# A change to a kernel

A Trainium2 kernel in raw Bass. Each change is traced through the code before it is run; then its result is given, and at the end why.

## The inputs

From the reference program:

~~~python
D_MODEL = 1024
BATCH = 1
SEQ = 256
DEPTH = 2
GRID_W = 64
CTX_LEN = 256
N_MIXERS = 3
D_FF = 4 * D_MODEL
DEEPNORM_ALPHA = (2 * DEPTH) ** 0.25
DEEPNORM_BETA = (8 * DEPTH) ** -0.25
LN_EPS = 1e-5
RMS_EPS = 1e-6
GLA_HEADS = 4
GLA_DK = D_MODEL // 2
GLA_DV = D_MODEL
GLA_HK = GLA_DK // GLA_HEADS
GLA_HV = GLA_DV // GLA_HEADS
GLA_RANK = 16
GLA_GATE_NORM = 16.0
GLA_CHUNK = 64
GLA_IN = 2 * GLA_DK + 2 * GLA_DV + 2 * GLA_RANK
SSD_DI = 2 * D_MODEL
SSD_HEADDIM = 64
SSD_HEADS = SSD_DI // SSD_HEADDIM
SSD_GROUPS = 8
SSD_REP = SSD_HEADS // SSD_GROUPS
SSD_STATE = 128
SSD_CONV = 5
SSD_CHUNK = 64
SSD_GN = SSD_GROUPS * SSD_STATE
SSD_CONV_DIM = SSD_DI + 2 * SSD_GN
SSD_IN = SSD_DI + SSD_CONV_DIM + 2 * SSD_HEADS
HY_ORDER = 2
HY_SHORT = 3
HY_EMB = 33
HY_FW = 64
HY_DECAY_TARGET = 1e-2
HY_FAST_DECAY = 0.3
HY_SLOW_DECAY = 1.5
HY_FILTER_GAIN = 0.05
HEAD_DIM = 64
ROPE_BASE = 10000.0
EPS = 1e-6
NEG_INF = -1e30
Q_BLOCK = 128
NA_HEADS = 8
NA_WIN_R = 8
NA_WIN_C = 16
def setup_inputs(seed=0):
    out = dict(first_inputs(seed))
    for name, value in second_inputs(seed + 1).items():
        if name != "x":
            out[name + "_2"] = value
    return out
def setup_inputs(seed=0):
    import zlib
    import numpy as np
    out = dict(_drawn_inputs(seed))
    spreads = {}
    factors = {'gla_b_a2': 5.122,
     'gla_norm': 8.0,
     'ssd_conv_b': 8.0,
     'ssd_d': 8.0,
     'ssd_norm': 8.0,
     'na_rpb_2': 8.0,
     'na_q_g_2': 8.0,
     'na_k_g_2': 8.0,
     'mla_cq_g_2': 8.0,
     'mla_ckv_g_2': 6.794,
     'mla_q_g_2': 8.0,
     'mla_k_g_2': 8.0,
     'diff_q_g_2': 8.0,
     'diff_k_g_2': 8.0,
     'diff_lk1_2': 5.045,
     'diff_lq2_2': 8.0,
     'diff_lk2_2': 3.063,
     'diff_subln_g_2': 3.768}
    for name, (base, spread) in spreads.items():
        noise = np.random.default_rng([zlib.crc32(name.encode()), seed]).standard_normal(out[name].shape)
        drawn = base * np.exp(spread * noise) if base else spread * noise
        out[name] = __import__('jax').numpy.asarray(drawn.astype(out[name].dtype))
    for name, factor in factors.items():
        out[name] = (out[name] * factor).astype(out[name].dtype)
    return out
~~~

## The kernel

This version passes the check below. Parts that the changes do not touch are left out, as marked.

~~~python
import math
from contextlib import ExitStack, contextmanager, nullcontext
import concourse.bass as bass
from concourse import mybir
from concourse.alu_op_type import AluOpType as ALU
F32 = mybir.dt.float32
F32R = mybir.dt.float32r
U8 = mybir.dt.uint8
ACT = mybir.ActivationFunctionType
AX_X = mybir.AxisListType.X
P = 128
D = 1024
KD = D // P
NCTX = 256
NLAT = 256
T = NCTX + NLAT
TT = T // P
CTX, LAT, ALL = (0, NCTX), (NCTX, T), (0, T)
ROW = 64
NCH = T // ROW
DEPTH = 2
ALPHA = (2 * DEPTH) ** 0.25
# ... lines 23 to 25 left out
GH, GDK, GDV = 4, 128, 256
GRANK = 16
GATE_NORM = 16.0
SG, SREP, SHD, SN = 8, 4, 64, 128
SH = SG * SREP
# ... lines 31 to 36 left out
MQK, MNOPE, MROPE = 96, 64, 32
# ... lines 38 to 44 left out
FIRST = 3
# ... lines 46 to 50 left out
AM = 2 * SLOT // P
# ... lines 52 to 58 left out
class Build:
    def __init__(self, nc, dram, ctx):
        self.nc, self.dram, self.ctx = nc, dram, ctx
# ... lines 62 to 75 left out
        self.phases = {}
# ... lines 77 to 81 left out
    def sem(self, name):
        name = SHARED.get(name, name)
        if name not in self.sems:
            self.sems[name] = self.ctx.enter_context(self.nc.semaphore(name))
            self.total[name] = self.base[name] = 0
        return self.sems[name]
    def tick(self, name, by=1):
        sem = self.sem(name)
        self.total[SHARED.get(name, name)] += by * self.times
        return sem
    def nth(self, name, n):
        self.sem(name)
        return self.base[SHARED.get(name, name)] + n
# ... lines 95 to 105 left out
    def plan(self, phase, sources, ends, engine, low=None, banks=BANKS):
        first, t0 = len(self.slots), len(self.tiles)
        for n, (src, kt, w) in enumerate(sources):
# ... lines 109 to 124 left out
                self.release.append(("product_done", len(self.tiles)))
# ... lines 126 to 130 left out
        self.phases[phase] = (first, len(sources), t0, len(self.tiles) - t0)
# ... lines 132 to 137 left out
        self.phases[phase] = (len(self.slots), 0, g, 1)
# ... lines 139 to 144 left out
    def stream(self, sp, phase, ahead=False):
# ... lines 146 to 163 left out
    def round_weights(self, act, upto):
        upto = min(upto, len(self.slots) - 1)
        for n in range(self.next_split["act"], upto + 1):
            if self.slots[n][3]:
                if self.round_nth[n] > RING:
                    name, count = self.split_release[self.round_nth[n] - 1 - RING]
                    act.wait_ge(self.sem(name), count)
                act.wait_ge(*self.weights_in(n))
                act.activation(self.part(self.whi_r, n), self.slot(n), ACT.Copy)\
                    .then_inc(self.tick("weights_rounded"), 1)
        self.next_split["act"] = max(self.next_split["act"], upto + 1)
    def split_weights(self, engine, name, upto):
        upto = min(upto, len(self.slots) - 1)
        for n in range(self.next_split[name], upto + 1):
            if self.slots[n][3] == name:
                engine.wait_ge(self.sem("weights_rounded"), self.round_nth[n])
                engine.tensor_tensor(self.part(self.wlo_r, n), self.slot(n), self.part(self.whi, n), ALU.subtract)\
                    .then_inc(self.tick(f"weights_split_{name}"), 1)
        self.next_split[name] = max(self.next_split[name], upto + 1)
# ... lines 183 to 200 left out
    def evacuated(self, g):
        _, engine, nth = self.tiles[g]
        return self.sem(f"evacuated_{engine}"), nth + 1
# ... lines 204 to 210 left out
    def product(self, pe, g, out_of, pairs, first=True, last=True, frees=True):
        if first:
            self.wait_bank(pe, g)
        for i, (l, r) in enumerate(pairs):
            ins = pe.matmul(out_of(self.bank(g)), l, r, start=first and i == 0, stop=last and i == len(pairs) - 1,
                            skip_group_check=not (first and last))
        if last:
# ... lines 218 to 228 stand in the diff
                xh, xl = self.input((a, e))(k)
                for i, (l, r) in enumerate(((hi, xh), (hi, xl), (lo, xh))):
                    ins = pe.matmul(self.bank(g + j)[:, a:e], l, r, start=k == 0 and i == 0, stop=k == KD - 1 and i == 2,
                                    skip_group_check=True)
                if k == KD - 1:
                    ins.then_inc(self.tick("product_done"), 1)
# ... lines 235 to 249 left out
    def products(self, pe, phase, j, cols, parts):
        s0, _, t0, _ = self.phases[phase]
        pe.wait_ge(*self.weights_split(s0 + j))
        self.product(pe, t0 + j, lambda x: x[:, cols[0]:cols[1]], self.passes(s0 + j, slice(0, P), parts))
    def products_by_token(self, pe, phase, s, parts):
        s0, _, t0, _ = self.phases[phase]
# ... lines 256 to 261 left out
    def first_products_by_token(self, pe, phase):
        s0, _, t0, _ = self.phases[phase]
# ... lines 264 to 276 left out
    def sb(self, stack, name, shape, dt=F32):
        self.names[name] = self.names.get(name, -1) + 1
        if self.names[name]:
            name += f"_{self.names[name]}"
        return stack.enter_context(self.nc.sbuf_tensor(name, shape, dt))
# ... lines 282 to 287 left out
        b.psum = ctx.enter_context(nc.psum_tensor("psum", [P, 8, 512], F32))
# ... lines 289 to 292 left out
        b.H1 = b.sb(ctx, "h1", [P, KD, T])
        b.H2 = b.sb(ctx, "h2", [P, KD, T])
        b.ident = b.sb(ctx, "ident", [P, P])
# ... lines 296 to 298 left out
        b.cols = b.sb(ctx, "cols", [P, 5, P])
        b.eps = b.sb(ctx, "eps", [P, 2])
        b.mod1 = b.sb(ctx, "mod1", [P, DEPTH, 48, 2])
# ... lines 302 to 343 left out
    def feature_major(phase, w, engine="act", low="pool", banks=BANKS):
# ... lines 345 to 380 left out
        gate = tiles(d["w_in_2"][l][:, a:a + D], KD)
# ... lines 382 to 403 left out
def ada_step(b, pe, phase, i, bank, own=False):
    s0, _, t0, _ = b.phases[phase]
# ... lines 406 to 409 left out
    for q in range(4):
# ... lines 411 to 413 left out
        ins = pe.matmul(b.psum[32 * q:32 * q + 32, bank, :], b.ada_c[:, blk, k, :],
                        b.slot(n)[:, 0, q % 2 * 512:(q % 2 + 1) * 512], start=k == 0, stop=k == KD - 1,
                        skip_group_check=True)
# ... lines 417 to 422 left out
    before = ADA_ROUND[phase] + r
    act.wait_ge(b.sem("product_done"), g + 1)
# ... lines 425 to 430 left out
        ins = pe.transpose(b.psum[:, bank, t * P:(t + 1) * P], b.ada_flat[:, t * P:(t + 1) * P], b.ident[:])
# ... lines 432 to 434 left out
def ada_finish(b, engine, r, src):
# ... lines 436 to 439 left out
    bias = b.cols[:, where[0], where[1] + m0:where[1] + m0 + AM].rearrange("p (q t) -> p q t", q=4)
    engine.tensor_tensor(mod[:, m0:m0 + AM, :].rearrange("p (q t) v -> p q t v", q=4), src,
                         bias.unsqueeze(3).broadcast_to([P, 4, 4, 2]), ALU.add).then_inc(b.tick("vectors_biased"), 1)
    engine.wait_ge(b.sem("vectors_biased"), b.all("vectors_biased"))
    for m in (m0, m0 + KD):
        v = mod[:, m:m + KD, :]
        vec = m // KD % (3 if blk else 6)
        if vec in ((1,) if blk else (1, 4)):
            engine.tensor_scalar(v, v, 1.0, None, ALU.add).then_inc(b.tick("vectors_shifted"), 1)
            if blk:
                engine.wait_ge(b.sem("vectors_shifted"), b.all("vectors_shifted"))
                l = m // (3 * KD)
                gain = b.cols[:, C_NORMG[0], C_NORMG[1] + l * KD:C_NORMG[1] + (l + 1) * KD]
                engine.tensor_tensor(v, v, gain.unsqueeze(2).broadcast_to([P, KD, 2]), ALU.mult)
        elif not blk and vec in (2, 5):
            engine.tensor_scalar(v, v, 1.0 / ALPHA, None, ALU.mult)
class VectorSums:
    def __init__(self, b, ring, accs, vectors, banks, late=None):
        self.b, self.ring, self.accs, self.vectors = b, ring, accs, vectors
        self.late, self.late_from = late if late else (None, len(vectors) * KD)
        self.SUM, self.TURNED = banks
# ... lines 461 to 517 left out
        src = self.b.psum[:, self.TURNED, :].rearrange("p (t v h w) -> p h t v w", t=4, v=2, h=2)
# ... lines 519 to 538 left out
        bias = b.cols[:, where[0], at:at + KD].rearrange("p (h t) -> p h t", h=2).unsqueeze(3).broadcast_to([P, 2, KD // 2, 2])
# ... lines 540 to 559 left out
        self.b, self.tok, self.rows, self.crow, self.room = b, tok, rows, crow, room
# ... lines 561 to 640 left out
        for name, dst in (("c_snake", b.snake), ("c_ones", b.ones), ("c_half_ones", b.half_ones)):
# ... lines 642 to 691 left out
        dve.wait_ge(b.sem("vectors_shifted"), b.all("vectors_shifted"))
def input_parts(b, st, raw=None):
# ... lines 694 to 707 left out
        ins = dve.tensor_scalar(b.raw[:, k % 2, a:e], b.H1[:, k, a:e], b.mod1[:, l, sc + k, v:v + 1],
                                b.mod1[:, l, sh + k, v:v + 1], ALU.mult, ALU.add)
# ... lines 710 to 718 left out
def residual(b, dve, l, gate, seg, g, m, rate=None):
    b.split_weights(dve, "dve", b.last_slot(g) + AHEAD)
    dve.wait_ge(b.sem("product_done"), g + 1)
    src = b.bank(g)
    if rate is not None:
        src, (a, e) = rate[1], seg
# ... lines 725 to 731 left out
        ins = dve.scalar_tensor_tensor(b.H1[:, m, a:e], src[:, a:e], b.mod1[:, l, gate * KD + m, v:v + 1],
                                       b.H1[:, m, a:e], ALU.mult, ALU.add)
    ins.then_inc(b.reads_out(g), 1)
class LayerSums:
    SHIFT, SUM, SQUARES = 4, 5, 6
    RING = 4
    def __init__(self, b, st, l, gate, seg, g0, late, rate=None, sq=None, acc=None):
        self.b, self.l, self.gate, self.seg, self.g0, self.late = b, l, gate, seg, g0, late
# ... lines 740 to 769 left out
        pe.wait_ge(b.sem("tile_squared"), b.nth("tile_squared", KD))
        add(self.SQUARES, self.sq[:, (KD - 1) % self.RING, :], False)
    def scalar(self, act, m):
# ... lines 773 to 780 left out
        act.activation(self.sq[:, m % self.RING, :], self.tile(m), ACT.Square).then_inc(b.tick("tile_squared"), 1)
    def vector(self, dve, beside=None):
# ... lines 783 to 791 left out
        def add_square(m):
            if m >= 2:
                dve.wait_ge(b.sem("squares_summed"), b.nth("squares_summed", m - 1))
            dve.wait_ge(b.sem("tile_squared"), b.nth("tile_squared", m + 1))
            dve.tensor_tensor(self.acc[:, 1, :], self.sq[:, 0, :] if m == 1 else self.acc[:, 1, :], self.sq[:, m % self.RING, :],
                              ALU.add).then_inc(b.tick("squares_summed"), 1)
        for m in range(KD):
# ... lines 799 to 813 left out
            if beside:
                beside(m)
def layer_affine(b, act, l, i, seg, k):
# ... lines 817 to 823 stand in the diff
    MEAN, SUM, SQUARES, RATE = 4, 5, 6, 7
    parts = [(v, x) for v, x in enumerate((LAT, CTX)) if seg == ALL or v == 0]
    w0 = (2 * l + i) * KD
    st = ExitStack()
    with st:
        stat = b.sb(st, "ln_stat", [P, 3, TT])
# ... lines 830 to 834 left out
        def wide(c):
            return b.cols[:, c[0], c[1] + w0:c[1] + w0 + KD].unsqueeze(2).broadcast_to([P, KD, 2])
        def tile(k):
            return b.H1[:, k, a:e]
# ... lines 839 to 844 stand in the diff
                    b.load(sp, q0 + FIRST - 1 + RAW)
            @block.tensor
            def _(pe):
                def spread(bank, row):
                    for t in range(nt):
                        ins = pe.matmul(b.psum[:, bank, t * P:(t + 1) * P], stat[:, row, t:t + 1].broadcast_to([P, P]), b.ident[:],
                                        start=t == 0, stop=t == nt - 1, skip_group_check=True)
                    return ins
                pe.wait_ge(b.sem("mean_ready"), b.nth("mean_ready", 1))
                spread(MEAN, 0).then_inc(b.tick("mean_spread"), 1)
                pe.wait_ge(b.sem("rates_ready"), b.nth("rates_ready", 1))
                spread(RATE, 2).then_inc(b.tick("rate_spread"), 1)
# ... lines 857 to 859 left out
                else:
                    for k in range(KD):
# ... lines 862 to 867 left out
                        ins.then_inc(b.tick("square_added"), 1)
            @block.scalar
            def _(act):
# ... lines 871 to 873 left out
                act.activation(stat[:, 2, 0:nt], stat[:, 2, 0:nt], ACT.Sqrt, bias=b.eps[:, 0:1])\
                    .then_inc(b.tick("deviation_ready"), 1)
# ... lines 876 to 878 left out
                for k in range(KD):
                    act.wait_ge(b.sem("scaled"), b.nth("scaled", k + 1))
                    if follow:
                        raw_free(b, act, k)
                        for v, (c, d) in parts:
                            ins = act.activation(b.raw[:, k % 2, c:d], b.H1[:, k, c:d], ACT.Identity,
                                                 bias=gains[:, 1, k, v:v + 1], scale=gains[:, 0, k, v:v + 1])
# ... lines 886 to 891 left out
                            act.wait_ge(b.sem("square_added"), b.nth("square_added", k - 1))
# ... lines 893 to 900 left out
                    dve.tensor_tensor(tile(k), tile(k), b.psum[:, RATE, 0:n], ALU.mult).then_inc(b.tick("scaled"), 1)
# ... lines 902 to 908 left out
                dve.wait_ge(b.sem("deviation_ready"), b.nth("deviation_ready", 1))
# ... lines 910 to 915 left out
                dve.wait_ge(b.sem("rate_spread"), b.nth("rate_spread", 1))
# ... lines 917 to 927 left out
            def _(pool):
                if follow:
                    sh, sc = (0, KD) if follow[1] == 0 else (3 * KD, 4 * KD)
                    pool.wait_ge(b.sem("vectors_shifted"), b.all("vectors_shifted"))
# ... lines 932 to 938 left out
def finish_layer(b, l, seg, dst):
# ... lines 940 to 942 left out
    st = ExitStack()
    with st:
        second = l == 0
# ... lines 946 to 960 left out
        hid_lo_r, hid_hi_r = hid_lo[:].bitcast(F32R), hid_hi[:].bitcast(F32R)
# ... lines 962 to 968 stand in the diff
            SUMS = {(0, 10): 0, (0, HT + 3): 1, (0, HT + 10): 2, (1, 2): 3, (1, 10): 4, (1, HT): 5, (1, HT + 11): 6}
            TURNS = {(0, 11): 0, (0, HT + 4): 1, (0, HT + 11): 2, (1, 3): 3, (1, 11): 4, (1, HT + 2): 5, (1, HT + 13): 6}
            @block.sync
# ... lines 972 to 981 stand in the diff
                            b.load(sp, ups[i][0] + j + AHEAD + RAW)
                            vectors.load(sp, min(i * 2 * HT + j + 2, 6 * KD - 1))
                    b.stream(sp, f"ffn{l}_up{i}")
                    if second and i == 0:
# ... lines 986 to 995 left out
            @block.tensor
# ... lines 997 to 1003 stand in the diff
                        ins = pe.transpose(b.psum[:, 4 + k % 4, t * P:(t + 1) * P], tok[:, t, k], b.ident[:])
                    ins.then_inc(b.tick("tile_turned"), 1)
                for i in range(2):
                    for j in range(0 if i else FIRST, HT):
# ... lines 1008 to 1016 left out
                        if not second and i == 0 and j == KD + 5:
                            pe.wait_ge(b.sem("norm_added"), b.nth("norm_added", KD))
                            pe.matmul(b.psum[:, 7, 0:NCTX], b.ones[:], context_rate[:], start=True, stop=True)\
                                .then_inc(b.tick("square_added"), 1)
                    s0, count, t0, _ = downs[i]
# ... lines 1022 to 1039 left out
                    act.wait_ge(b.sem("squared"), b.nth("squared", i * HT + j + 1))
# ... lines 1041 to 1055 left out
                        act.wait_ge(b.sem("square_added"), b.nth("square_added", 1))
# ... lines 1057 to 1060 left out
                        act.wait_ge(b.sem("scaled"), b.nth("scaled", k + 1))
# ... lines 1062 to 1072 left out
                        act.wait_ge(b.sem("product_done"), g + 1)
# ... lines 1074 to 1102 left out
            def _(dve):
# ... lines 1104 to 1118 left out
                        dve.wait_ge(b.sem("deviation_ready"), b.nth("deviation_ready", 1))
                        dve.reciprocal(context_rate[:], context_rate[:]).then_inc(b.tick("rates_ready"), 1)
                        dve.wait_ge(b.sem("rates_ready"), b.nth("rates_ready", 1))
# ... lines 1122 to 1131 left out
                for i in range(2):
                    for j in range(HT):
# ... lines 1134 to 1136 left out
                        dve.tensor_tensor(hid[:, j % NH, :], hid[:, j % NH, :], hid[:, j % NH, :], ALU.mult)\
                            .then_inc(b.tick("squared"), 1)
# ... lines 1139 to 1157 left out
def gla_layer(b):
    st = ExitStack()
    with st:
        qk = b.sb(st, "gla_qk", [P, GH, 2, T])
        v = b.sb(st, "gla_v", [P, TT, D])
        gate = b.sb(st, "gla_gate", [P, KD, T])
        cum = b.sb(st, "gla_cum", [P, 2, GH, T])
        qT, kT = qk[:, :, 0, :], qk[:, :, 1, :]
        stat = b.sb(st, "gla_stat", [P, GH, TT])
        oT = qk[:].rearrange("p h a t -> p (h a) t")
        room = [x[:].rearrange(s) for x, s in ((qk, "p h a t -> p (h a t)"), (v, "p t n -> p (t n)"),
                                               (gate, "p k t -> p (k t)"), (cum, "p z h t -> p (z h t)"))]
# ... lines 1170 to 1176 stand in the diff
            ins = pe.matmul(b.psum[:, bank, t:t + 1], sq[:, vt, t * P:(t + 1) * P], b.ones[:, 0:1],
                            start=vt == 0 and t == 0, stop=vt == 1 and t == TT - 1, skip_group_check=True)
    ins.then_inc(b.tick("square_added"), 1)
def gla_project(b, qT, kT, v, gate, cum, room):
    d = b.dram
    st = ExitStack()
    with st:
# ... lines 1184 to 1194 left out
        with b.stage() as block:
# ... lines 1196 to 1282 left out
                    act.wait_ge(b.sem("product_done"), vt + j + 1)
                    act.activation(v[:, j, 0:512], b.bank(vt + j), ACT.Copy).then_inc(b.reads_out(vt + j), 1)
                b.round_weights(act, a0 + AHEAD)
                act.wait_ge(b.sem("product_done"), at + 1)
# ... lines 1287 to 1291 left out
                        act.wait_ge(b.sem("product_done"), g + 1)
# ... lines 1293 to 1302 left out
                    act.wait_ge(b.sem("product_done"), gt + m + 1)
# ... lines 1304 to 1312 left out
            def _(dve):
# ... lines 1314 to 1335 left out
                for n in range(RING - 1, end):
# ... lines 1337 to 1339 left out
                    b.split_weights(dve, "dve", n)
                    for m in range(ADDED[n - 1], ADDED[n]):
                        vectors.add(dve, m)
# ... lines 1343 to 1348 stand in the diff
    INV = 1.0 / GATE_NORM
    SIZES = [P // 2] + LEVELS
    NL = len(SIZES)
    NI = NL + 1
# ... lines 1353 to 1356 left out
    st = ExitStack()
    with st:
# ... lines 1359 to 1408 left out
        with b.stage() as block:
# ... lines 1410 to 1418 left out
            def _(pe):
# ... lines 1420 to 1422 left out
                        pe.wait_ge(b.sem("score_taken"), b.nth("score_taken", m - 1))
# ... lines 1424 to 1446 left out
                        pe.wait_ge(b.sem("vectors_copied"), b.nth("vectors_copied", 1))
# ... lines 1448 to 1461 left out
                    pe.wait_ge(b.sem("score_taken"), b.nth("score_taken", (h + 1) * NL))
# ... lines 1463 to 1465 left out
                        pe.wait_ge(b.sem("output_copied"), b.nth("output_copied", 2 * h))
                        pe.wait_ge(b.sem("sums_copied"), b.nth("sums_copied", h))
# ... lines 1468 to 1480 left out
                for h in range(GH):
# ... lines 1482 to 1484 left out
                    for n in range(NL):
                        scores(h, n + 1)
                        if (h, n) in TURN:
                            r = TURN[h, n]
                            pe.wait_ge(b.sem("key_hat_copied"), b.nth("key_hat_copied", 2 * h))
                            if r:
                                pe.wait_ge(b.sem("vectors_copied"), b.nth("vectors_copied", r))
# ... lines 1492 to 1500 left out
                        if n == 5 and h:
                            pe.wait_ge(b.sem("output_copied"), b.nth("output_copied", 2 * h))
                            pe.wait_ge(b.sem("tile_squared"), b.nth("tile_squared", 2 * h))
                            add_squares(b, pe, OUT[0], sq)
                        for i in range(STEPS[n]):
# ... lines 1506 to 1512 stand in the diff
                    act.wait_ge(b.sem("diffs_ready"), b.nth("diffs_ready", 1))
# ... lines 1514 to 1522 left out
                def half_factors(h, i):
# ... lines 1524 to 1527 left out
                    for z in range(2):
                        for c in range(CH):
                            at = c * P + (1 - z if i == 0 else z) * P // 2
                            cols = slice(at, at + P // 2)
                            ins = act.activation(halves[:, i, cols], cum[:, z, h, cols], ACT.Exp,
                                                 bias=middles[:, i, z, h, c:c + 1], scale=(1 - 2 * i) * INV)
# ... lines 1534 to 1570 left out
                    act.wait_ge(b.sem("output_copied"), b.nth("output_copied", 2 * h + 2))
                    if h:
                        act.wait_ge(b.sem("square_added"), b.nth("square_added", h))
                    for vt in range(2):
                        act.activation(sq[:, vt, :], oT[:, 2 * h + vt, :], ACT.Square).then_inc(b.tick("tile_squared"), 1)
                def copy_sums(h):
                    act.wait_ge(b.sem("square_added"), b.nth("square_added", h + 1))
                    act.activation(stat[:, h, :], b.psum[:, OUT[0], 0:TT], ACT.Copy).then_inc(b.tick("sums_copied"), 1)
                def copy_vectors(r):
                    act.wait_ge(b.sem("vectors_turned"), b.nth("vectors_turned", r + 1))
                    if r:
                        act.wait_ge(b.sem("vectors_biased"), b.nth("vectors_biased", r))
                    act.activation(vec, ada_turned(b, TURNED), ACT.Copy).then_inc(b.tick("vectors_copied"), 1)
# ... lines 1584 to 1589 left out
                    act.wait_ge(b.sem("product_done"), vt + j + 1)
                    act.activation(v[:, j, 512:D], b.bank(vt + j), ACT.Copy).then_inc(b.reads_out(vt + j), 1)
                for h in range(GH):
                    for n in range(NL):
# ... lines 1594 to 1608 left out
                            copy_vectors(VECTORS_OUT[h, n])
                        if n in (4, 5):
# ... lines 1611 to 1617 stand in the diff
                def finish_vectors(r):
                    pool.wait_ge(b.sem("vectors_copied"), b.nth("vectors_copied", r + 1))
# ... lines 1620 to 1623 left out
            def _(dve):
# ... lines 1625 to 1633 left out
                def take_score(h, it):
# ... lines 1635 to 1642 left out
                    else:
                        dve.wait_ge(b.sem("score_taken"), b.nth("score_taken", m))
                        ins = dve.copy_predicated(score[:, h % 2],
                                                  masks[:, it - 2, :].unsqueeze(1).broadcast_to([P, TT, P]), made)
                    ins.then_inc(b.tick("score_taken"), 1)
# ... lines 1648 to 1685 left out
                for h in range(GH):
                    for n in range(NL):
# ... lines 1688 to 1699 left out
                        elif n == NR - 1 and h + 1 < GH:
                            make_diffs(dve, (h + 1) * NR)
                        if n == 3:
                            hats(h)
# ... lines 1704 to 1709 stand in the diff
        input_parts(b, st, False)
        squares = b.sb(st, "gla_squares", [P, 4, T])
        sums = LayerSums(b, st, 0, 2, ALL, b.phases["gla_out"][2], FIRST, sq=squares)
        with b.stage() as block:
            w0, _, wt, _ = b.phases["gla_out"]
            LAST = GH - 1
            RATE = (4, 5, 6, 7)
            SUM = b.banks[wt + FIRST][0]
            @block.sync
            def _(sp):
# ... lines 1720 to 1738 stand in the diff
                sums.tensor_shift(pe)
                b.product(pe, wt + FIRST, lambda x: x, pairs[3 * KD // 2:], first=False)
                for j in range(FIRST + 1, KD):
                    b.products(pe, "gla_out", j, ALL, b.input(ALL))
# ... lines 1743 to 1759 stand in the diff
                    b.round_weights(act, w0 + m + AHEAD)
                    if m == FIRST:
                        for j in range(FIRST):
# ... lines 1763 to 1766 left out
            @block.vector
            def _(dve):
# ... lines 1769 to 1798 stand in the diff
                        scaled(m + 1)
                    split(m)
                sums.vector(dve)
def ssd_layer(b):
    st = ExitStack()
    with st:
        xs = b.sb(st, "ssd_x", [P, TT, SDI])
        bt = b.sb(st, "ssd_b", [P, NCTX // P, SG * SN])
        bT, cT = b.H2[:, :, NCTX:T], b.H1[:, :, 0:NCTX]
# ... lines 1808 to 1810 left out
        tok = b.sb(st, "ssd_tok", [P, 6, 2 * SH])
# ... lines 1812 to 1817 left out
        power = b.sb(st, "ssd_power", [P, 2, NLAT])
        ssd_core(b, xs, bt, bT, cT, y, z, s, tok, dskip, rows, pick, unit, hide, power)
        ssd_out(b, y, s, power)
def ssd_project(b, xs, bt, bT, cT, z, s, tok, dskip, rows, pick, unit, hide):
    d = b.dram
    R = 2 * SH
    dx, de, dt, dta, cum, wt, late, raw = (s[0:R, i // 4, (i % 4) * T:(i % 4 + 1) * T] for i in range(8))
# ... lines 1825 to 1827 left out
    NC = 4
    NX, NB = SDI // P, SDI // P + SG
    st = ExitStack()
    with st:
# ... lines 1832 to 1838 left out
        with b.stage() as block:
# ... lines 1840 to 1877 left out
                act.wait_ge(b.sem("product_done"), dtile + 1)
# ... lines 1879 to 1890 left out
                    act.wait_ge(b.sem("product_done"), zt + m + 1)
# ... lines 1892 to 1925 left out
            def _(dve):
# ... lines 1927 to 1954 left out
                def conv_tile(m):
                    dve.wait_ge(b.sem("product_done"), xt + m + 1)
# ... lines 1957 to 1963 left out
                    dst = conv[:, m % NC, c0:T].rearrange("p (s t) -> p s t", s=segs)
# ... lines 1965 to 1987 left out
def ssd_core(b, xs, bt, bT, cT, y, gates, s, tok, dskip, rows, pick, unit, hide, power):
    HW = SREP * SHD
    UNITS = 2 * SREP
    NE = 3
    LAG = 2
    EW = SREP * (T + NLAT)
    rows_r, pick_r, unit_r, hide_r = (x[:].bitcast(F32R) for x in (rows, pick, unit, hide))
    psum = b.psum[:].rearrange("p b n -> p (b n)")
    def heads(ap):
        return ap.rearrange("p (h w) -> p h w", w=SHD)
    def spread(ap):
        return ap.unsqueeze(2).broadcast_to([P, SH, SHD])
# ... lines 2000 to 2006 stand in the diff
        SEGS, SCORE, ADA = 3, 4, 3
        def main(g):
            return mixers[:, g % NE * EW:g % NE * EW + SREP * T].rearrange("p (r t q) -> p r t q", r=SREP, t=2)
# ... lines 2010 to 2015 left out
        with b.stage() as block:
# ... lines 2017 to 2069 left out
                        pe.wait_ge(b.sem("mixed_gated"), b.nth("mixed_gated", g - 1))
# ... lines 2071 to 2129 left out
            def _(act):
                for h in range(SH // 2):
                    ins = act.activation(work[:, 3, h * SHD:(h + 1) * SHD], xs[:, 1, h * SHD:(h + 1) * SHD], ACT.Copy,
                                         scale=tok[:, 5, SH + h:SH + h + 1])
                ins.then_inc(b.tick("weighted_act"), 1)
                def copy_state(i):
                    act.wait_ge(b.sem("state_made"), b.nth("state_made", i + 1))
# ... lines 2137 to 2147 stand in the diff
                        for z in range(2):
                            u = g * UNITS + 2 * r + z
# ... lines 2150 to 2152 left out
                            act.activation(extra(g)[:, r, 1 - z, :], b.psum[:, u % SEGS, NLAT:3 * P], ACT.Exp,
                                           bias=tok[:, 1 - z, h:h + 1]).then_inc(b.tick("decayed"), 1)
                    if g == SG - 1:
# ... lines 2156 to 2161 stand in the diff
                    pool.tensor_tensor(heads(y[:, t, :]), heads(xs[:, 2 + t, :]), spread(dskip[:]), ALU.mult)\
                        .then_inc(b.tick("skip_ready"), 1)
# ... lines 2164 to 2173 left out
                pool.wait_ge(b.sem("vectors_copied"), b.nth("vectors_copied", 1))
                ada_finish(b, pool, 8, vec)
            @block.vector
            def _(dve):
# ... lines 2178 to 2182 left out
                for n in range(8):
# ... lines 2184 to 2189 left out
                    dve.tensor_tensor(quarters(share), quarters(b.psum[:, 4 + 2 * half:6 + 2 * half, :]
                                                                .rearrange("p b (i n) -> p (b i) n", i=2)),
                                      tok[:, 2 + t, h0:h0 + SH // 2].rearrange("p (k h) -> p k h", k=4).unsqueeze(3)
                                      .broadcast_to([P, 4, SREP, SHD]), ALU.mult).then_inc(b.tick("part_scaled"), 1)
# ... lines 2194 to 2197 left out
                def gate(g):
                    dve.wait_ge(b.sem("mixed"), b.nth("mixed", g + 1))
# ... lines 2200 to 2215 stand in the diff
                    dve.tensor_tensor(m, m, extra(g), ALU.add).then_inc(b.tick("directions_added"), 1)
                    dve.wait_ge(b.sem("scores_made"), b.nth("scores_made", g + 1))
                    dve.wait_ge(b.sem("directions_added"), b.nth("directions_added", g + 1))
                    m = main(g).rearrange("p r t q -> p r (t q)")
                    dve.tensor_tensor(m, m, b.psum[:, SCORE, :].unsqueeze(1).broadcast_to([P, SREP, T]), ALU.mult)\
# ... lines 2221 to 2228 stand in the diff
    with st:
        rate = b.sb(st, "ssd_rate", [P, NLAT])
        yh = b.sb(st, "ssd_out_hi", [P, NF, NLAT])
# ... lines 2232 to 2237 left out
        with b.stage() as block:
            w0, _, wt, wn = b.phases["ssd_out"]
            SUM = 4
# ... lines 2241 to 2244 left out
            def _(pe):
# ... lines 2246 to 2248 left out
                def first_product(f):
                    s, k = f // KD, f % KD
                    pe.wait_ge(b.sem("output_split"), b.nth("output_split", f + 1))
                    if k == 0:
                        pe.wait_ge(*b.weights_split(w0 + s))
# ... lines 2254 to 2257 left out
                ins.then_inc(b.tick("square_added"), 1)
                for f in range(NF):
                    first_product(f)
                for s in range(2, 2 * wn):
                    pe.wait_ge(*b.weights_split(w0 + s))
# ... lines 2263 to 2273 left out
                act.wait_ge(b.sem("square_added"), b.nth("square_added", 1))
# ... lines 2275 to 2345 left out
                def spread():
                    pe.wait_ge(b.sem("rates_ready"), b.nth("rates_ready", 1))
                    for t in range(nt):
                        ins = pe.matmul(b.psum[:, RATE, a + t * P:a + (t + 1) * P], stat[:, t:t + 1].broadcast_to([P, P]), b.ident[:],
                                        start=t == 0, stop=t == nt - 1, skip_group_check=True)
                    ins.then_inc(b.tick("rate_spread"), 1)
# ... lines 2352 to 2703 left out
                def deviation(u):
                    kind, j = units[u]
                    if kind == "q":
                        act.wait_ge(b.sem("squares_summed"), b.nth("squares_summed", u + 1))
                    else:
                        act.wait_ge(b.sem("tail_added"), b.nth("tail_added", u + 1 - NQ))
                    act.activation(dev[:, u, 0, :], ss[:, u, :], ACT.Sqrt,
                                   bias=rate[:, 0, j:j + 1] if kind == "q" else b.eps[:, 1:2], scale=1.0 / MQK)\
                        .then_inc(b.tick("deviation_ready"), 1)
# ... lines 2713 to 3169 left out
def deviation(b, act, gq, ss):
    act.wait_ge(b.sem("squares_summed"), b.nth("squares_summed", gq + 1))
    x = ss[:, gq, :]
    act.activation(x, x, ACT.Sqrt, bias=b.eps[:, 1:2], scale=1.0 / P).then_inc(b.tick("deviation_ready"), 1)
# ... lines 3174 to 3671 left out
~~~

## The check

Each version is built for the chip and then run in the instruction-level simulator with its race detector on. The run must end, and the outputs must be finite and agree with the reference within bounds. A version can fail by a data race, a semaphore race, a deadlock, NaN or inf, wrong values, a read of memory that it has not written, or a refusal by the build. The simulator fills memory that was never written with NaN and refuses most reads of bytes that still belong to an earlier tile.

## Change 1, to the kernel above

~~~diff
--- before.py
+++ after.py
@@ -218,11 +218,13 @@
             ins.then_inc(self.tick("product_done"), 1)
         elif frees:
             ins.then_inc(self.tick("weights_used"), 1)
-    def first_products(self, pe, n, g, cols):
+    def first_products(self, pe, n, g, cols, beside=None):
         for j in range(len(cols)):
             pe.wait_ge(*self.weights_split(n + j))
             self.wait_bank(pe, g + j)
         for k in range(KD):
+            if beside:
+                beside(k)
             pe.wait_ge(self.sem("input_split"), self.nth("input_split", k + 1))
             for j, (a, e) in enumerate(cols):
                 hi, lo = self.part(self.whi_r, n + j)[:, k, :], self.part(self.wlo_r, n + j)[:, k, :]
@@ -817,7 +819,7 @@
     w = (2 * l + i) * KD + k
     x = b.H1[:, k, seg[0]:seg[1]]
     act.activation(x, x, ACT.Identity, bias=column(b, C_LNB, w), scale=column(b, C_LNG, w)).then_inc(b.tick("layer_normed"), 1)
-def layer_norm_stage(b, l, i, seg, dst, follow=None, room=None):
+def layer_norm_stage(b, l, i, seg, dst, follow=None, room=None, bring=None):
     a, e = seg
     n = e - a
     nt = n // P
@@ -839,6 +841,8 @@
         with b.stage() as block:
             @block.sync
             def _(sp):
+                if bring:
+                    bring(sp)
                 if follow:
                     b.load(sp, follow[2] + RING + RAW - 1)
                 else:
@@ -962,7 +966,11 @@
         tok = b.H2[:, :, NCTX:T].rearrange("p k (t f) -> p t k f", t=2)
         u0, _, t0, _ = b.phases[f"ffn{l}_up0"]
         sums = LayerSums(b, st, l, 5, seg, b.phases[f"ffn{l}_down1"][2], 2, sq=hid, acc=b.raw)
-        layer_norm_stage(b, l, 0, seg, b.H1, (l, 1, u0, t0, [seg] * FIRST))
+        def bring_tokens(sp):
+            for t in range(2):
+                sp.dma_start(tok[:, t], b.dram["ctx_2"][0][t * P:(t + 1) * P].rearrange("p (k f) -> p k f", f=P))\
+                    .then_inc(b.tick("tokens_in", 16), 16)
+        layer_norm_stage(b, l, 0, seg, b.H1, (l, 1, u0, t0, [seg] * FIRST), None, None if second else bring_tokens)
         with b.stage() as block:
             ups = [b.phases[f"ffn{l}_up{i}"] for i in range(2)]
             downs = [b.phases[f"ffn{l}_down{i}"] for i in range(2)]
@@ -972,10 +980,6 @@
             def _(sp):
                 if second:
                     vectors.load(sp, 1)
-                else:
-                    for t in range(2):
-                        sp.dma_start(tok[:, t], b.dram["ctx_2"][0][t * P:(t + 1) * P].rearrange("p (k f) -> p k f", f=P))\
-                            .then_inc(b.tick("tokens_in", 16), 16)
                 for i in range(2):
                     if second:
                         for j in range(HT):
@@ -997,7 +1001,7 @@
             def _(pe):
                 def turn_tokens(k):
                     if k == 0:
-                        pe.wait_ge(b.sem("tokens_in"), b.nth("tokens_in", 32))
+                        pe.wait_ge(b.sem("tokens_in"), b.nth("tokens_in", 0))
                     if k >= 4:
                         pe.wait_ge(b.sem("tile_copied"), b.nth("tile_copied", k - 3))
                     for t in range(2):
@@ -1170,7 +1174,7 @@
         with b.joined():
             gla_project(b, qT, kT, v, gate, cum, room)
             gla_core(b, qk, v, cum, oT, stat)
-        gla_out(b, oT, gate, stat)
+            gla_out(b, oT, gate, stat)
 def add_squares(b, pe, bank, sq):
     for vt in range(2):
         for t in range(TT):
@@ -1343,6 +1347,11 @@
                     if n in (3 * RING + 3, 5 * RING):
                         vectors.finish(dve, {15: 0, 20: 1}[n], False)
                 vectors.finish(dve, 2, False)
+def spread_rate(b, pe, stat, h):
+    for t in range(TT):
+        ins = pe.matmul(b.psum[:, 4 + h, t * P:(t + 1) * P], stat[:, h, t:t + 1].broadcast_to([P, P]), b.ident[:],
+                        start=t == 0, stop=t == TT - 1, skip_group_check=True)
+    ins.then_inc(b.tick("rate_spread"), 1)
 def gla_core(b, qk, v, cum, oT, stat):
     d = b.dram
     qT, kT = qk[:, :, 0, :], qk[:, :, 1, :]
@@ -1506,7 +1515,13 @@
                             ada_step(b, pe, "ada_core", h * HS + sum(STEPS[:n]) + i, ADA)
                 addends(GH - 1, 2)
                 ada_turn(b, pe, "ada_core", 1, TURNED)
+                pe.wait_ge(b.sem("rates_ready"), b.nth("rates_ready", 1))
+                pe.wait_ge(b.sem("score_taken"), b.nth("score_taken", GH * NL))
+                spread_rate(b, pe, stat, 0)
+                spread_rate(b, pe, stat, 1)
                 outputs(GH - 1)
+                pe.wait_ge(b.sem("vectors_copied"), b.nth("vectors_copied", 2))
+                spread_rate(b, pe, stat, 2)
             @block.scalar
             def _(act):
                 def first_halves():
@@ -1611,7 +1626,11 @@
                             copy_keys(h, n - 4)
                         if (h, n) in SUMS_OUT:
                             ada_copy(b, act, "ada_core", SUMS_OUT[h, n], ADA)
+                act.wait_ge(b.sem("sums_copied"), b.nth("sums_copied", GH - 1))
+                act.activation(stat[:, 0:GH - 1, :], stat[:, 0:GH - 1, :], ACT.Sqrt, bias=b.eps[:, 1:2], scale=1.0 / GDV)\
+                    .then_inc(b.tick("deviation_ready"), 1)
                 copy_vectors(1)
+                b.round_weights(act, b.phases["gla_out"][0])
                 copy_output(GH - 1)
             @block.gpsimd
             def _(pool):
@@ -1704,6 +1723,8 @@
                 take_score(GH - 1, NI - 1)
                 states(GH - 1, 1)
                 states(GH - 1, 2)
+                dve.wait_ge(b.sem("deviation_ready"), b.nth("deviation_ready", 1))
+                dve.reciprocal(stat[:, 0:GH - 1, :], stat[:, 0:GH - 1, :]).then_inc(b.tick("rates_ready"), 1)
 def gla_out(b, oT, gate, stat):
     st = ExitStack()
     with st:
@@ -1720,19 +1741,15 @@
                 b.stream(sp, "gla_out")
             @block.tensor
             def _(pe):
-                def spread(h):
-                    for t in range(TT):
-                        ins = pe.matmul(b.psum[:, RATE[h], t * P:(t + 1) * P], stat[:, h, t:t + 1].broadcast_to([P, P]), b.ident[:],
-                                        start=t == 0, stop=t == TT - 1, skip_group_check=True)
-                    ins.then_inc(b.tick("rate_spread"), 1)
-                pe.wait_ge(b.sem("rates_ready"), b.nth("rates_ready", 1))
-                for h in range(LAST):
-                    spread(h)
-                pe.wait_ge(b.sem("squared"), b.nth("squared", 2))
-                add_squares(b, pe, SUM, squares)
-                pe.wait_ge(b.sem("rates_ready"), b.nth("rates_ready", 2))
-                spread(LAST)
-                b.first_products(pe, w0, wt, [ALL] * FIRST)
+                def last_head(k):
+                    if k == 1:
+                        pe.wait_ge(b.sem("squared"), b.nth("squared", 2))
+                        add_squares(b, pe, SUM, squares)
+                    if k == 3:
+                        pe.wait_ge(b.sem("rates_ready"), b.nth("rates_ready", 1))
+                        spread_rate(b, pe, stat, LAST)
+                pe.wait_ge(b.sem("output_copied"), b.nth("output_copied", 0))
+                b.first_products(pe, w0, wt, [ALL] * FIRST, last_head)
                 pe.wait_ge(*b.weights_split(w0 + FIRST))
                 pairs = b.passes(w0 + FIRST, slice(0, P), b.input(ALL))
                 b.product(pe, wt + FIRST, lambda x: x, pairs[0:3 * KD // 2], last=False, frees=False)
@@ -1743,17 +1760,15 @@
                 sums.tensor_last(pe)
             @block.scalar
             def _(act):
-                def deviation(h, src):
-                    act.activation(stat[:, h, :], src, ACT.Sqrt, bias=b.eps[:, 1:2], scale=1.0 / GDV)\
-                        .then_inc(b.tick("deviation_ready"), 1)
-                deviation(slice(0, LAST), stat[:, 0:LAST, :])
+                act.wait_ge(b.sem("output_copied"), b.nth("output_copied", 0))
                 for vt in range(2):
                     act.activation(squares[:, vt, :], oT[:, 2 * LAST + vt, :], ACT.Square).then_inc(b.tick("squared"), 1)
-                b.round_weights(act, w0)
-                act.wait_ge(b.sem("square_added"), b.nth("square_added", 1))
-                deviation(LAST, b.psum[:, SUM, 0:TT])
                 b.round_weights(act, w0 + FIRST - 1)
                 for m in range(KD):
+                    if m == 3:
+                        act.wait_ge(b.sem("square_added"), b.nth("square_added", 1))
+                        act.activation(stat[:, LAST, :], b.psum[:, SUM, 0:TT], ACT.Sqrt, bias=b.eps[:, 1:2], scale=1.0 / GDV)\
+                            .then_inc(b.tick("deviation_ready"), 1)
                     act.wait_ge(b.sem("normed"), b.nth("normed", m + 1))
                     act.activation(b.UH_r[:, m, :], oT[:, m, :], ACT.Copy).then_inc(b.tick("input_rounded"), 1)
                 for m in range(KD):
@@ -1769,30 +1784,30 @@
                 def gated(m):
                     if m >= 2 * LAST:
                         dve.wait_ge(b.sem("squared"), b.nth("squared", m - 2 * LAST + 1))
+                    else:
+                        dve.wait_ge(b.sem("tile_squared"), b.nth("tile_squared", 0))
                     dve.tensor_tensor(oT[:, m, :], oT[:, m, :], gate[:, m, :], ALU.mult).then_inc(b.tick("gated"), 1)
                 def scaled(m):
                     dve.wait_ge(b.sem("gated"), b.nth("gated", m + 1))
-                    dve.wait_ge(b.sem("rate_spread"), b.nth("rate_spread", m // 2 + 1))
+                    dve.wait_ge(b.sem("rate_spread"), b.nth("rate_spread", m // 2 + 1 - LAST))
                     dve.scalar_tensor_tensor(oT[:, m, :], oT[:, m, :], column(b, C_GLAN, m % 2), b.psum[:, RATE[m // 2], :],
                                              ALU.mult, ALU.mult).then_inc(b.tick("normed"), 1)
                 def split(m):
                     dve.wait_ge(b.sem("input_rounded"), b.nth("input_rounded", m + 1))
                     dve.tensor_tensor(b.UL_r[:, m, :], oT[:, m, :], b.UH[:, m, :], ALU.subtract).then_inc(b.tick("input_split"), 1)
-                def rates(n, h):
-                    dve.wait_ge(b.sem("deviation_ready"), b.nth("deviation_ready", n))
-                    dve.reciprocal(stat[:, h, :], stat[:, h, :]).then_inc(b.tick("rates_ready"), 1)
                 gated(0)
-                rates(1, slice(0, LAST))
                 gated(1)
                 gated(2)
                 b.split_weights(dve, "dve", w0)
-                rates(2, LAST)
+                scaled(0)
                 b.split_weights(dve, "dve", w0 + 1)
-                scaled(0)
-                b.split_weights(dve, "dve", w0 + FIRST - 1)
                 scaled(1)
                 split(0)
+                b.split_weights(dve, "dve", w0 + FIRST - 1)
                 for m in range(1, KD):
+                    if m == 4:
+                        dve.wait_ge(b.sem("deviation_ready"), b.nth("deviation_ready", 1))
+                        dve.reciprocal(stat[:, LAST, :], stat[:, LAST, :]).then_inc(b.tick("rates_ready"), 1)
                     if m + 2 < KD:
                         gated(m + 2)
                     if m + 1 < KD:
@@ -2000,7 +2015,7 @@
     st = ExitStack()
     with st:
         mixers = b.sb(st, "ssd_work", [P, NE * EW])
-        square = b.sb(st, "ssd_square", [P, 2, NLAT])
+        square = b.H2[:, 0:4, 0:NCTX].rearrange("p (i n) t -> p i n t", i=2)
         work = mixers[:, 0:4 * SDI].rearrange("p (a n) -> p a n", a=4)
         part = b.H2[:, :, 0:NCTX]
         vec = b.ada_vec[:].rearrange("p (q t) v -> p q t v", q=4)
@@ -2137,11 +2152,19 @@
                     z, a = i // 2, i % 2 * SDI // 2
                     act.activation(s[:, z, a:a + SDI // 2], psum[:, z * SDI + a:z * SDI + a + SDI // 2], ACT.Copy)\
                         .then_inc(b.tick("state_copied"), 1)
+                def squares(g):
+                    act.wait_ge(b.sem("mixed_gated"), b.nth("mixed_gated", g + 1))
+                    if g >= 3:
+                        act.wait_ge(b.sem("power_added"), b.nth("power_added", g - 2))
+                    o = power if g == 0 else square[:, g % 2]
+                    act.activation(o[:], y[:, :, g * 2 * P:(g + 1) * 2 * P], ACT.Square).then_inc(b.tick("mixed_squared"), 1)
                 for i in range(3):
                     copy_state(i)
                 for g in range(SG):
                     if g >= NE:
                         act.wait_ge(b.sem("mixed"), b.nth("mixed", g - NE + 1))
+                    if g > NE:
+                        squares(g - NE - 1)
                     for r in range(SREP):
                         if g == 0 and r == 1:
                             copy_state(3)
@@ -2156,6 +2179,8 @@
                         ada_copy(b, act, "ada_scan", 0, ADA)
                         act.wait_ge(b.sem("vectors_turned"), b.nth("vectors_turned", 1))
                         act.activation(vec, ada_turned(b, ADA), ACT.Copy).then_inc(b.tick("vectors_copied"), 1)
+                for g in range(SG - NE - 1, SG):
+                    squares(g)
             @block.gpsimd
             def _(pool):
                 def skip(t):
@@ -2200,16 +2225,11 @@
                     v = y[:, :, g * 2 * P:(g + 1) * 2 * P]
                     dve.tensor_tensor(v, b.psum[:, 6 + g % 2, :].rearrange("p (i n) -> p i n", i=2), gates[:, 2 * g:2 * g + 2, :],
                                       ALU.mult).then_inc(b.tick("mixed_gated"), 1)
-                    dve.wait_ge(b.sem("mixed_gated"), b.nth("mixed_gated", g + 1))
-                    if g == 0:
-                        dve.tensor_tensor(power[:], v, v, ALU.mult).then_inc(b.tick("power_added"), 1)
-                    else:
-                        if g >= 2:
-                            dve.wait_ge(b.sem("power_added"), b.nth("power_added", g))
-                        dve.tensor_tensor(square[:], v, v, ALU.mult).then_inc(b.tick("mixed_squared"), 1)
-                        dve.wait_ge(b.sem("mixed_squared"), b.nth("mixed_squared", g))
-                        dve.wait_ge(b.sem("power_added"), b.nth("power_added", g))
-                        dve.tensor_tensor(power[:], power[:], square[:], ALU.add).then_inc(b.tick("power_added"), 1)
+                def add_power(g):
+                    dve.wait_ge(b.sem("mixed_squared"), b.nth("mixed_squared", g + 1))
+                    if g >= 2:
+                        dve.wait_ge(b.sem("power_added"), b.nth("power_added", g - 1))
+                    dve.tensor_tensor(power[:], power[:], square[:, g % 2], ALU.add).then_inc(b.tick("power_added"), 1)
                 for g in range(SG):
                     dve.wait_ge(b.sem("decayed"), b.nth("decayed", (g + 1) * UNITS))
                     m = main(g)[:, :, :, 0:P]
@@ -2221,8 +2241,13 @@
                         .then_inc(b.tick("mixes_ready"), 1)
                     if g >= LAG:
                         gate(g - LAG)
+                    if g >= LAG + 3:
+                        add_power(g - LAG - 2)
                 for g in range(SG - LAG, SG):
+                    add_power(g - 2)
                     gate(g)
+                for g in range(SG - 2, SG):
+                    add_power(g)
 def ssd_out(b, y, s, power):
     NF = SDI // P
     st = ExitStack()
~~~

### Trace

1. Hunks in order.
 - `first_products` gains `beside(k)`, called before the `input_split` wait.
 - `layer_norm_stage` gains `bring`; its SP queue runs it first.
 - `finish_layer` moves the two `tokens_in` DMAs, into `b.H2[:, :, NCTX:T]`, to the norm stage when `l == 1`. The PE wait becomes `nth(…, 0)`.
 - `gla_out` moves inside `b.joined()`.
 - `spread_rate` writes PSUM bank `4 + h`.
 - Core PE gets the spreads of heads 0, 1, 2; core ACT gets the Sqrt of `stat[:, 0:3]` and one weight round; core DVE gets the reciprocal.
 - `gla_out` moves the last head's sums and spread into `first_products`, with a new DVE and ACT order.
 - `ssd_core` puts `square` in `H2[:, 0:4, 0:NCTX]`, squares on ACT, adds on DVE with a lag.

2. Meaning of `nth(name, 0)`. The code gives `self.base[...] + n`. The update of `base` is left out, but constants such as `nth("square_added", 1)` in successive stages need a base taken at stage entry. Then `nth("tokens_in", 0)` is 32 if no earlier stage used it: two DMAs of 16 each, and the wait is for the full count. Both DMAs share the semaphore, but only the sum of both is waited on, so early engine increments cannot satisfy it.

3. Tokens in the norm stage. Does anything there use H2 columns 256 to 511? The destination is `b.H1`, and the printed ACT follow branch writes `b.raw` from H1. The printed lines touch no H2. The remaining lines of the stage are left out. The source is an input and the target shape is the same as before.

4. Core tail, dependency chain. ACT waits `sums_copied` 3 (`copy_sums` for heads 0, 1, 2; `add_squares` runs for h = 1, 2, 3 at n == 5), then Sqrt raises `deviation_ready` to 1. DVE, after `states(3, 2)`, waits on it and raises `rates_ready` to 1. PE waits for that after `addends(3, 2)` and `ada_turn`. Could PE be holding something that DVE or ACT needs? DVE needs scores and addends, both issued earlier on PE; ACT needs the third `square_added`, issued earlier. `outputs(3)` comes later and only `copy_output(3)` needs it. ACT's `copy_vectors(1)` needs `vectors_turned` 2, issued before the PE wait, and `vectors_biased` 1 from Pool. No cycle in the printed lines.

5. Banks of the spreads. Banks 4 and 5 are written after `rates_ready` and `score_taken` GH*NL. The DVE increment follows its `states` reads in program order, and the queue is FIFO, so its PSUM reads are behind it. Bank 6 is written after `vectors_copied` 2, which is ACT's second copy from `TURNED`. Constants for `OUT`, `ADA` and `TURNED` are left out. In each bank, start on t == 0 and the following starts False on disjoint columns are correct: the first clears the bits of the bank, the others overwrite. fp32 operands and the broadcast stationary are those of the removed `spread`.

6. Early weight round. `round_weights(act, w0)` waits on the release of the rounded slot and on `weights_in`. If the load sits in the next stage's SP queue, a joined SP still reaches it without ACT's `copy_output`, as far as printed. `next_split` prevents a second round.

7. Removed barrier before `gla_out`. Its new tensors may lie over core scratch. The first ACT line is `wait_ge(output_copied, nth 0)`, so squares and `UH_r` are written only after the last outputs were copied, hence after PE's output reads. DVE's `split(0)` waits `input_rounded` 1, which follows that ACT wait, so `UL_r` is also behind it. PE waits on `output_copied` too before banks 0 to 3.

8. `oT` in place. `gated(0..5)` waits `tile_squared` at its total, so ACT's reads of heads 0 to 2 are finished and the head's copies too. `gated(6)` waits `squared` 1, `gated(7)` waits `squared` 2. `oT` overlays q and k of the same head; those reads precede its output copy.

9. `rate_spread` counts. Base is 3. `scaled(0)`: 0 + 1 - 3 = -2, value 1, head 0 spread. `scaled(2)`: value 2. `scaled(4)`: value 3. `scaled(6)`: value 4, the LAST spread in bank 7. Only PE increments it under this name, so each threshold has one meaning.

10. `gla_out` order. PE k = 0 needs `input_split` 1 and three split weights; DVE gives them after `split(0)`. At k = 1 PE waits `squared` 2, then adds squares. ACT before round m = 3 waits `square_added` 1, reads SUM and goes on to `input_rounded` 4. DVE at m = 3 does `scaled(4)` and `split(3)`; at m = 4 it waits `deviation_ready`, makes `rates_ready` 1. PE at k = 3 waits for that before `input_split` 4, and spreads. DVE at m = 5 then runs `scaled(6)`. No cycle. The first product into SUM follows the k = 3 wait, so ACT's read is over.

11. Other readers once behind a barrier. `residual` reads `b.mod1` gate 2 on DVE, while core's Pool runs `finish_vectors`. The gate branch of `ada_finish` ends in an increment-free `tensor_scalar`. Is gate 2 of layer 0 among Pool's rounds? The three `vectors.finish(dve, …)` calls in `gla_project` are on DVE, but the vector list and the core's round numbers are left out. This stays an unseen place.

12. SSD, ACT side. In-loop squares: g = 4 gives 0, g = 5 gives 1, 6 gives 2, 7 gives 3; the tail gives 4 to 7. Square 0 goes to `power`, others to `square[:, g % 2]`, all [P, 2, 256]. Square 3 waits `power_added` 1, which is `add_power(1)`, the last reader of slot 1. Square 7 waits 5, `add_power(5)`. Slots hold.

13. SSD, DVE side. `add_power` 1, 2, 3 at g = 5, 6, 7; then 4, gate 6, 5, gate 7, 6, 7: seven additions, each once. At g = 5 it waits `mixed_squared` 2; ACT's square 1 needs `mixed_gated` 2, given by gate 1 at g = 3. At g = 7, square 3 needs gate 3 at g = 5. Square 5 needs gate 5 at g = 7. All earlier, so no cycle. `add_power(g)` waits `power_added` g - 1, the preceding sum.

14. `square` over `part`. Both use H2 columns 0 to 255. The first write, square 1, follows `mixed_gated` 2, so two mixed groups are done, which should come after the carried state parts enter y. Some of DVE's lines on `part` are left out. `bT` is in columns 256 on and is disjoint.

15. Weighing. Counts, slots and cycles close. The riskiest access is the write of `UH_r` and squares over core scratch without a barrier, closed by ACT's `output_copied` wait. Open places are the `mod1` gate and the `part` overlay; a fault there would be a data race. The forecast is a pass.

Verdict before the run: it passes the check (chance of passing: 70 in 100).

### Result

The version failed with a data race.

~~~text
RaceCondition: Single-core race (core 0)
READ(mod1) without proper synchronization with prior op WRITE(mod1) which is Pool instruction #14, but this READ is only synchronized with Pool instructions through #13.
Prior Instruction I-2441 :  PL TensorScalarPtr wait:S[vectors_biased]>=2 out=[dt.float32@mod1_set+32:[[192, 128], [1, 16]]] in=[dt.float32@mod1_set+32:[[192, 128], [1, 16]], 0.7071067811865475] op0=AluOpType.mult reverse0=False op1=AluOpType.bypass reverse1=False apply_transpose=False is_tensor_scalar_addr=False is_scalar_tensor_tensor=False is_tensor_tensor_scan=False negate_second_output=False 
Current Instruction I-3138 : DVE TensorScalarPtr wait:S[product_done]>=29 out=[dt.float32@h1_set+256:[[4096, 128], [1, 256]]] in=[dt.float32@psum_set+256:[[4096, 128], [1, 256]], dt.float32@mod1_set+32:[[192, 128], [1, 1]], dt.float32@h1_set+256:[[4096, 128], [1, 256]]] op0=AluOpType.mult reverse0=False op1=AluOpType.add reverse1=False apply_transpose=False is_tensor_scalar_addr=False is_scalar_tensor_tensor=True is_tensor_tensor_scan=False negate_second_output=False 
~~~

## Trying a fix

Step 11 left this place open. Pool #14, I-2441, is the gate scaling by 0.7071067811865475 at `mod1` offset 32; DVE I-3138 is `residual`, synchronized only through #13. Moving `gla_out` inside `b.joined()` exposed it. The repair to try is a completion increment there and a DVE wait before `sums.vector`.

~~~diff
--- before.py
+++ after.py
@@ -455,5 +455,5 @@
                 engine.tensor_tensor(v, v, gain.unsqueeze(2).broadcast_to([P, KD, 2]), ALU.mult)
         elif not blk and vec in (2, 5):
-            engine.tensor_scalar(v, v, 1.0 / ALPHA, None, ALU.mult)
+            engine.tensor_scalar(v, v, 1.0 / ALPHA, None, ALU.mult).then_inc(b.tick("vectors_shifted"), 1)
 class VectorSums:
     def __init__(self, b, ring, accs, vectors, banks, late=None):
@@ -1814,4 +1814,5 @@
                         scaled(m + 1)
                     split(m)
+                dve.wait_ge(b.sem("vectors_shifted"), b.all("vectors_shifted"))
                 sums.vector(dve)
 def ssd_layer(b):
~~~

The DVE wait now counts every vector increment traced so far, the gate scaling included, so each `residual` follows Pool's write. Pool's rounds need ACT's vector copies, which do not wait on `gla_out`, so no cycle appears. Risks are a left-out wait that counts `vectors_shifted` by number and the SSD `square` over `part`, which the first fault may have hidden. A pass is somewhat likelier than not. Chance of passing: 69 in 100.

The patched version passed the check.

The pass confirms the missing order between Pool's gate write and `residual`, and the patch cures it; the patched version was not run on a chip. The added wait counts `vectors_shifted` only, not the bias additions, which raise `vectors_biased`. That `b.all` gives the count of all its increments traced so far rests on a left-out body. If so, the wait may also cover vectors that `residual` does not read, and DVE gives up that overlap with Pool before `sums.vector(dve)`. Neither hunk was tested alone.

## Why change 1 failed

A write on one engine's queue is ordered before another engine's read only by an increment at or after the write and a wait that reaches it. Before the change, the order very likely came from the boundary that `b.joined()` removes; its body is left out. The new waits on `output_copied` and `tile_squared` count ACT's increments and reach no Pool increment at or after the gate write.

The Trainium skill's architecture overview calls unsynced access by two engines a real hazard, so a chip could read an unscaled gate.

The trace in hindsight. Step 11 reached the place and let it go, as "an unseen place". Step 15 repeated "the `mod1` gate" as open and still called a pass. One ground for leaving it open was that DVE's own `vectors.finish` calls might have made gate 2.

The printed lines pointed the other way. Pool's `finish_vectors(r)` runs in the core. ACT's `copy_vectors(1)` waits there for `vectors_biased` 1, which can carry the first round's bias addition on to DVE, but not a gate scaling behind it. That fits the message, where DVE is synchronized through #13 and not #14 (inferred, since the round numbers are left out). None of the printed DVE waits in `gla_out` names a Pool increment, and the gate write had none to name. The patched version supplies both.

Step 7 checked the removed boundary only for scratch that is overlaid and for banks 0 to 3. Step 15 ranked the write of `UH_r` and squares as the riskiest access, and no step listed, per engine, which last writes of the core the next stage reads.

The recounts in steps 9, 12 and 13 (`rate_spread`, the `square` slots and the seven additions) hold. The other open place, `square` over `part`, raised no message in the run that passed.

To carry over. When a change joins a stage to the one before it, take each engine's writes in the earlier stage that the later stage reads, including small side work such as vectors finished on Pool, and find the increment and the wait that carry each to its reader. A write with no increment of its own, and nothing after it on that engine that is awaited, is unordered for a reader on another engine.
